# A change to a kernel

A Trainium2 kernel in raw Bass. Each change is traced through the code before it is run; then its result is given, and at the end why.

## The inputs

From the reference program:

~~~python
D_MODEL = 2048
BATCH = 1
SEQ = 256
DEPTH = 1
N_META = 16
CHUNK = 64
NORM_EPS = 1e-6
NEG_BIG = -1e30
F_FLOOR = 1e-12
BRANCH_WIDTH = 1024
N_BRANCH = 3
A_HEADS = 8
A_DK = 128
A_DV = BRANCH_WIDTH // A_HEADS
B_HEADS = 4
B_DQK = 128
B_DV = BRANCH_WIDTH // B_HEADS
B_CONV = 4
C_HEADS = 16
C_DH = BRANCH_WIDTH // C_HEADS
C_DECAY_RANK = 64
C_ICLR_RANK = 64
C_LN_EPS = 64e-5
SPLITS = (
    A_HEADS * A_DK, A_HEADS * A_DK, BRANCH_WIDTH, BRANCH_WIDTH,
    B_HEADS * B_DQK, B_HEADS * B_DQK, BRANCH_WIDTH, BRANCH_WIDTH,
    B_HEADS, B_HEADS, BRANCH_WIDTH,
    BRANCH_WIDTH, BRANCH_WIDTH, BRANCH_WIDTH, C_DECAY_RANK, C_ICLR_RANK,
    BRANCH_WIDTH,
    D_MODEL, D_MODEL, D_MODEL,
)
N_IN = sum(SPLITS)
C_SHIFT_WIDTH = 3 * BRANCH_WIDTH + C_DECAY_RANK + C_ICLR_RANK
_first_inputs = first_inputs
_narrow_inputs = first_inputs
DEPTH_2 = 2
D_MIX = 2 * D_MODEL
EPS = 1e-6
POOL_WIDTH = D_MIX // 4
POOL_WINDOWS = (2, 4, 8, 16)
POOL_GROUP = POOL_WIDTH // 4
def setup_inputs(seed=0):
    out = dict(first_inputs(seed))
    for name, value in second_inputs(seed + 1).items():
        if name != "x":
            out[name + "_2"] = value
    return out
def setup_inputs(seed=0):
    import zlib
    import numpy as np
    out = dict(_drawn_inputs(seed))
    spreads = {}
    factors = {'meta_tokens_2': 8.0,
     'pre_norm_w_2': 6.095,
     'post_norm_w_2': 8.0,
     'pool_scale_2': 8.0,
     'conv_b_2': 64.0,
     'dt_bias_2': 4.188,
     'a_log_2': 15.417,
     'd_skip_2': 64.0,
     'ssd_norm_w_2': 64.0}
    for name, (base, spread) in spreads.items():
        noise = np.random.default_rng([zlib.crc32(name.encode()), seed]).standard_normal(out[name].shape)
        drawn = base * np.exp(spread * noise) if base else spread * noise
        out[name] = jnp.asarray(drawn.astype(out[name].dtype))
    for name, factor in factors.items():
        out[name] = (out[name] * factor).astype(out[name].dtype)
    return out
~~~

## The kernel

This version passes the check below. Parts that the changes do not touch are left out, as marked.

~~~python
from contextlib import ExitStack
import numpy as np
import concourse.bass as bass
from concourse import mybir
ALU = mybir.AluOpType
ACT = mybir.ActivationFunctionType
F32 = mybir.dt.float32
U8 = mybir.dt.uint8
AX_X = mybir.AxisListType.X
P = 128
D = 2048
KT = D // P
SEQ, META = 256, 16
T = SEQ + META
TT = [(0, 128), (128, 128), (256, 16)]
W8 = 8
SLOTS = 4
BLK = 256
# ... lines 19 to 70 left out
def vector_columns(stacks):
    at = {}
    for g, stack in enumerate(stacks):
# ... lines 74 to 76 left out
            row += n
    return at
# ... lines 79 to 85 stand in the diff
    for d in (128, 64):
        rot = d // 4
        half = rot // 2
        inv = np.power(np.float32(500000.0), -(np.arange(half, dtype=np.float32) * np.float32(2.0) / np.float32(rot)))
# ... lines 90 to 103 left out
class Turn:
    def __init__(self):
        self.n = 0
    def go(self, k=1):
        self.n += k
        return self.n
    def now(self, more=0):
        return self.n + more
# ... lines 112 to 115 left out
def build(nc, ins, out):
# ... lines 117 to 119 left out
    with ctx:
# ... lines 121 to 125 left out
        xnT = sb("xnT", [P, KT, T])
        merged = sb("merged", [P, KT, T])
        ring = sb("ring", [P, SLOTS, KT, BLK])
        G = sb("G", [P, 7, W8, T])
# ... lines 130 to 147 left out
        bank = [ctx.enter_context(nc.psum_tensor(f"bank{i}", [P, 512], F32)) for i in range(8)]
        g = [G[:, i] for i in range(7)]
        def flat(a):
            return a.rearrange("p a t -> p (a t)")
        def real(a):
            return a[:, :, META:T]
        S = {name: sem(name) for name in NAMES}
        w_loaded = [S[f"w_loaded{s}"] for s in range(SLOTS)]
        proj_full, proj_free = S["proj_full"], S["proj_free"]
        br_full, br_free = S["br_full"], S["br_free"]
        work_full, work_free = S["work_full"], S["work_free"]
        turn_full, turn_free = S["turn_full"], S["turn_free"]
        count = {e: Counts() for e in ("sp", "pe", "act", "dve", "pool")}
        tiles = {e: count[e]["tiles"] for e in ("sp", "pe", "act", "dve")}
# ... lines 162 to 164 left out
        uses = {"pe": [count["pe"][f"slot{s}"] for s in range(SLOTS)]}
# ... lines 166 to 178 left out
        last_use = [None] * SLOTS
        def slot_load(sp, s, src, k=KT, width=BLK):
            if last_use[s]:
                sp.wait_ge(*last_use[s])
            elif s == 0:
                q = k // 4
                sp.dma_start(ring[:, s, 0:q], src[:, 0:q]).then_inc(S["w_q0"], 16)
                sp.dma_start(ring[:, s, q:2 * q], src[:, q:2 * q]).then_inc(S["w_q1"], 16)
                for i in range(2):
                    sp.dma_start(x_tok[i][:, D // 2:D], x[0, i * P:(i + 1) * P, D // 2:D]).then_inc(S[f"x{i}_in"], 16)
                sp.dma_start(ring[:, s, 2 * q:3 * q], src[:, 2 * q:3 * q]).then_inc(S["w_q2"], 16)
                sp.dma_start(ring[:, s, 3 * q:k], src[:, 3 * q:k]).then_inc(w_loaded[s], 16)
                return
            sp.dma_start(ring[:, s, 0:k, 0:width], src).then_inc(w_loaded[s], 16)
        def section_load(sp, w, col, n):
            wv = w.rearrange("(k p) n -> p k n", p=P)
            t0 = tiles["sp"].go(8 * n) - 8 * n
# ... lines 196 to 207 left out
            last_use[0] = (proj_full, tiles["sp"].go(n))
# ... lines 209 to 212 left out
                last_use[s] = (proj_full, tiles["sp"].go())
            last_use[SLOTS - 1] = (S["st_dve"], units["sp"].go(len(columns)))
        def section_pe(pe, n, rhs, first=0):
# ... lines 216 to 226 left out
        def raw_section_pe(pe, step, second=None):
# ... lines 228 to 260 left out
        def section_act(act, n, dst, function=ACT.Copy, scale=1.0, first=0):
            t0 = tiles["act"].go(8 * n) - 8 * n
            with act.Fori(0, n) as i:
                for j in range(8):
                    act.wait_ge(proj_full, i * 8 + (t0 + j + 1))
                    act.activation(dst[:, bass.ds(i * 8 + j, 1), first:T], bank[j % 2][:, first:T].unsqueeze(1), function,
                                   scale=scale).then_inc(proj_free, 1)
        HALF = KT // 2
        MID = META + P
# ... lines 270 to 277 left out
        def unit_pe(pe, s, lo, x12, x22, x21, x11, skip=0):
            n = units["pe"].go() - 1
            t = tiles["pe"].go(1 + skip) - skip
            own = bank[(t - 1) % 2]
            u = uses["pe"][s].go()
            unit_slots.append((s, u))
            a11, a12, a21_less, a22 = quarters(s)
            s1, s2, s4 = sums
            def product(out_, weights, x, start):
                for k in range(HALF):
                    mm = pe.matmul(out_, weights[:, k, :], x(k), start=(start and k == 0), stop=(k == HALF - 1),
                                   skip_group_check=True)
# ... lines 290 to 310 left out
        def unit_first_act(act, d1, lo):
            n, own = units["act"].now(), bank[tiles["act"].now() % 2]
# ... lines 313 to 343 left out
            v.tensor_tensor(s1, a21, a22, ALU.add).then_inc(S["st_sum"], 1)
            v.drain()
            v.tensor_tensor(s2, s1, a11, ALU.subtract).then_inc(S["st_sum"], 1)
# ... lines 347 to 350 left out
            v.tensor_tensor(a21, a11, a21, ALU.subtract).then_inc(S["st_sum"], 1)
# ... lines 352 to 354 left out
            v.tensor_tensor(s4, a12, s2, ALU.subtract).then_inc(S["st_sum"], 1)
# ... lines 356 to 368 left out
            v.tensor_tensor(d2[:, MID:T], d2[:, MID:T], t5_at[n % 2], ALU.add).then_inc(S["st_dve"], 1)
# ... lines 370 to 393 left out
        def rms_root_act(act, first=0):
# ... lines 395 to 399 left out
        NM = D // BLK // 2
# ... lines 401 to 481 left out
        def plus_one_inverse(v, a):
            v.tensor_scalar(a, a, 1.0, None, ALU.add)
            v.drain()
            v.reciprocal(a, a)
            v.drain()
# ... lines 487 to 649 left out
            v.tensor_tensor(lt, raw, raw, ALU.subtract).then_inc(S["lb_in"], 1)
# ... lines 651 to 1091 left out
        first = flat(hT[:, 4:KT])
# ... lines 1093 to 1286 left out
            def wait():
                act.wait_ge(S["rk_in"], rk["act"]["in"].go())
# ... lines 1289 to 1371 left out
            def full():
                u = work["dve"].go()
                v.wait_ge(work_full, u)
                return wbank(u)
            def acted(n):
                v.wait_ge(S["rk_act"], n)
            def to(name):
                v.drain()
                v.nop().then_inc(S[name], 1)
# ... lines 1381 to 1691 left out
        def block_end_dve(v):
            tiles["dve"].go(KT)
            def accumulate(t):
                v.wait_ge(S["rms_sq"], count["dve"]["rms_sq"].go())
                sq, own, both = squares1[:, t, META:T], acc_own[:, META:T], acc_both[:, META:T]
# ... lines 1697 to 1744 left out
            v.drain()
        LAYERS = 2
# ... lines 1747 to 1753 stand in the diff
        pool_w = flat(wk)[:, 0:2048].rearrange("p (k n) -> p k n", n=256)
        rows = rest[0:32]
# ... lines 1756 to 1777 left out
        TQ = [(0, 16), (16, 128), (144, 128)]
        PT_AT = [0, 400, 272]
        PT_END = 656
        SCORED = [3, 6, 9, 12, 15]
        vtok = tok[:, 0:768].rearrange("p (i c) -> p i c", i=3)
# ... lines 1783 to 1795 stand in the diff
        x12 = flat(rest[:, 4:8])[:, 0:8 * P].rearrange("p (k t) -> p k t", t=P)
        x22 = flat(g[0])[:, 0:8 * P].rearrange("p (k t) -> p k t", t=P)
        x21 = flat(g[0])[:, 8 * P:8 * P + 8 * MID].rearrange("p (k t) -> p k t", t=MID)
        x11 = tok[:, EXPS * T:EXPS * T + 8 * MID].rearrange("p (k t) -> p k t", t=MID)
        unit_cols = [1024 + BLK * u for u in range(12)] + [4096 + BLK * u for u in range(12)] + \
                    [Q2_COL + BLK * u for u in range(4)]
# ... lines 1802 to 1818 left out
        def vec2(name, n, at=0):
            return pv[:, PVC2[name] + at:PVC2[name] + at + n]
        def decay_pieces(m0):
            out = []
            for a, (i, part) in enumerate(COLS):
                t0, n = TT[i]
                p0, p1 = max(t0, m0, PARTS[part][0]), PARTS[part][1]
# ... lines 1826 to 1831 stand in the diff
                    last_use[s] = (proj_full, tiles["sp"].now(2 * s + 2 - 8))
                def cols(c, n):
                    return w2_rows[:, bass.ds(layer * KT, KT), c:c + n]
                def section(c0, n):
                    t0 = tiles["sp"].go(8 * n) - 8 * n
                    for s in range(SLOTS):
                        slot_load(sp, s, cols(c0 + s * BLK, BLK))
                    if n > 1:
                        with sp.Fori(0, n - 1) as i:
                            for s in range(SLOTS):
                                sp.wait_ge(proj_full, i * 8 + (t0 + 2 * s + 2))
                                sp.dma_start(ring[:, s], w2_rows[:, bass.ds(layer * KT, KT),
                                                                 bass.ds(i * (SLOTS * BLK) + (c0 + (SLOTS + s) * BLK), BLK)])\
                                  .then_inc(w_loaded[s], 16)
# ... lines 1846 to 1848 left out
                sp.wait_ge(*last_use[0])
                for at, c0, n in ((0, DT2_COL, 32), (32, IK2_COL + 64, 16), (48, IK2_COL + 64, 16), (64, IK2_COL, 64)):
                    sp.dma_start(ring[:, 0, :, at:at + n], cols(c0, n)).then_inc(w_loaded[0], 16)
                last_use[0] = (proj_full, tiles["sp"].go())
                for u in range(UNITS):
                    s = unit_slot(u)
                    slot_load(sp, s, cols(unit_cols[u], BLK))
                    last_use[s] = (proj_full, tiles["sp"].go(1 + unit_skip(u)))
# ... lines 1857 to 1883 stand in the diff
                      .then_inc(w_loaded[s], 16)
                tiles["sp"].go(16)
        def layers_pool(pool):
            pool.dma_start(meta2, ins["meta_tokens_2"]).then_inc(S["meta2_in"], 16)
            pool.dma_start(tables, ins["rope"]).then_inc(S["rope_in"], 16)
            for layer in range(LAYERS):
                c = count["pool"]
                pool.wait_ge(S["heads_done"], c["heads_done"].go())
                for name, n, at, r in STACKS2:
                    src = ins[name].flatten().rearrange("(r b) -> r b", b=P)
                    pool.dma_start(tok[r:r + n, at:at + P], src[bass.ds(layer * n, n), :]).then_inc(S["p2_in"], 16)
                pool.dma_start(bias2, ins["dt_bias_2"][bass.ds(layer, 1), :].rearrange("a n -> n a")).then_inc(S["p2_in"], 16)
                pool.dma_start(alog2, ins["a_log_2"][bass.ds(layer, 1), :].rearrange("a n -> n a")).then_inc(S["p2_in"], 16)
                pool.dma_start(skips, ins["d_skip_2"][bass.ds(layer, 1), :].to_broadcast([P, 32])).then_inc(S["p2_in"], 16)
                pw = ins["pool_w_2"].rearrange("l g (k p) n -> p (l g k) n", p=P)
                pool.dma_start(pool_w, pw[:, bass.ds(layer * 8, 8), :]).then_inc(S["pw_in"], 16)
                m0 = begin(layer)
                for gr in range(4):
                    group = G[:, 2 + gr // 2, 4 * (gr % 2):4 * (gr % 2) + 4, m0:T]
                    pool.wait_ge(S["sq_done"], c["sq_done"].go())
# ... lines 1904 to 1919 left out
        def layers_pe(pe):
# ... lines 1921 to 1926 left out
            def wait(name, k=1):
                pe.wait_ge(S[name], count["pe"][name].go(k))
# ... lines 1929 to 1932 left out
            def tile(s, c, m, first=0):
                pe.wait_ge(proj_free, tiles["pe"].go())
                b = bank[(tiles["pe"].n - 1) % 2]
                project(b[0:m, first:T], s, c, m, first).then_inc(proj_full, 1)
            def loaded(s, parts=1):
                pe.wait_ge(w_loaded[s], 16 * uses["pe"][s].go(parts))
            for layer in range(LAYERS):
# ... lines 1940 to 1978 left out
                for half in range(2):
# ... lines 1980 to 1985 left out
                    for gr in range(2 * half, 2 * half + 2):
# ... lines 1987 to 1991 left out
                        for pair in range(4):
# ... lines 1993 to 1999 left out
                            wait("b2_pe", 3 if n == 0 else 2)
# ... lines 2001 to 2007 left out
                for s in range(2, SLOTS):
                    loaded(s)
                    for j in range(2):
                        tile(s, j * P, P)
# ... lines 2012 to 2035 stand in the diff
                mm.then_inc(work_full, 1)
                for i, (t0, n) in enumerate(TQ):
                    b = turn()
# ... lines 2039 to 2045 stand in the diff
                        first, second = turn(), turn()
# ... lines 2047 to 2059 stand in the diff
                        s0, sn = TQ[s]
                        for i in range(max(s, queries[0]), 3):
# ... lines 2062 to 2065 left out
                    b = turn()
                    for i in (1, 2):
# ... lines 2068 to 2074 stand in the diff
                        q0 = max(s0, m0)
                        mm = pe.matmul(b[:, q0:T], vtok[0:n, s, (h // 4) * P:(h // 4 + 1) * P],
# ... lines 2077 to 2085 stand in the diff
                        pe.wait_ge(proj_free, tiles["pe"].go())
                        for k in range(W8):
                            mm = pe.matmul(bank[j % 2][:, m0:T], wide[:, s, k, j * P:(j + 1) * P], mix[SUB + k][:, m0:T],
                                           start=(k == 0), stop=(k == W8 - 1))
                        mm.then_inc(proj_full, 1)
                    if s == 2 and layer != LAST:
                        wait("p2_in", 16 * N_P2)
# ... lines 2093 to 2101 left out
                pe.matmul(b[:, m0:T], ones, squares[:, KT - 1, m0:T], start=False, stop=True).then_inc(work_full, 1)
# ... lines 2103 to 2127 left out
        def layers_act(act):
            unit_base = units["act"].now()
            def wait(name, k=1):
                act.wait_ge(S[name], count["act"][name].go(k))
# ... lines 2132 to 2141 left out
            def tile(dst, m, first=0):
                act.wait_ge(proj_full, tiles["act"].go())
                act.activation(dst[:, first:T], bank[(tiles["act"].n - 1) % 2][0:m, first:T], ACT.Copy)\
                   .then_inc(proj_free, 1)
# ... lines 2146 to 2148 left out
            for layer in range(LAYERS):
# ... lines 2150 to 2168 left out
                    act.activation(sigmoid_slot()[:, m0:T], unit_tile(t)[:, m0:T], ACT.Sigmoid).then_inc(S["exp_in"], 1)
                def conv_first(t):
# ... lines 2171 to 2174 left out
                    act.activation(wk[:, t % W8, :], unit_tile(24 + t), ACT.Identity, bias=pv[:, cbias + t:cbias + t + 1],
                                   scale=pv[:, cw + 72 + t:cw + 73 + t]).then_inc(S["conv_out"], 1)
# ... lines 2177 to 2213 left out
                for half in range(2):
# ... lines 2215 to 2219 left out
                    for pair in range(8):
# ... lines 2221 to 2231 left out
                        wait("sq_in")
                        act.activation(G[:, 2 + half, pair, m0:T], G[:, 4 + half, pair, m0:T], ACT.Square).then_inc(S["sq_done"], 1)
                tile(kv_[:, 0, :], P)
                wait("b2_in")
# ... lines 2236 to 2238 left out
                act.activation(r4, r4, ACT.Exp, scale=-0.5)
                done()
                act.activation(kv_[0:64, 4, :], index_key, ACT.Copy)
# ... lines 2242 to 2253 stand in the diff
                        if h >= 2:
# ... lines 2255 to 2276 stand in the diff
                    act.activation(d[:, 272:400], b[:, 272:400], ACT.Copy).then_inc(turn_free, 1)
# ... lines 2278 to 2285 stand in the diff
                    act.activation(squares[:, k, m0:T], xnT[:, k, m0:T], ACT.Square, scale=SQ).then_inc(S["rms_sq"], 1)
                    if k == 12 and layer != LAST:
                        b = turned()
                        act.activation(pv[:], b[:, 0:2 * P], ACT.Copy).then_inc(turn_free, 1)
                rms_root_act(act, m0)
            for q in range(4):
                for i in range(2 if q < 3 else 1):
                    act.wait_ge(S["out_full"], 2 * q + i + 1)
                    act.activation(out_sb[i][:, 512 * q:512 * q + 512], bank[out_banks[2 * q + i]][:, :], ACT.Copy)\
                       .then_inc(S["out_ready"], 1)
        def layers_dve(v):
            def wait(name, k=1):
                v.wait_ge(S[name], count["dve"][name].go(k))
            def full():
                v.wait_ge(work_full, work["dve"].go())
                return wbank(work["dve"].n)
            def to(name):
                v.drain()
                v.nop().then_inc(S[name], 1)
# ... lines 2305 to 2313 left out
            for layer in range(LAYERS):
# ... lines 2315 to 2342 left out
                def gate(t):
                    wait("exp_in")
                    slot = exps[:, (count["dve"]["exp_used"].go() - 1) % EXPS, m0:T]
                    z = unit_tile(t)[:, m0:T]
                    v.tensor_tensor(z, z, slot, ALU.mult).then_inc(S["exp_used"], 1)
# ... lines 2348 to 2406 left out
                def conv_silu(t):
                    wait("exp_in")
                    slot = exps[:, (count["dve"]["exp_used"].go() - 1) % EXPS, :]
                    v.tensor_tensor(unit_tile(24 + t), wk[:, t % W8, :], slot, ALU.mult).then_inc(S["exp_used"], 1)
# ... lines 2411 to 2459 left out
                def rope(n):
                    dst, j, kind = ROPE_TILES[n]
                    r0 = 0 if dst is kv_k or dst is kv_i else m0
                    live, half, cos, sin = (slice(0, 32), 16, cosA, sinA) if kind == "A" else (slice(0, 96), 8, cosI, sinI)
# ... lines 2464 to 2530 left out
                to("b2_in")
                wait("b2_act")
                for k in range(KT):
                    y = G[:, 4 + k // 8, k % 8, m0:T]
# ... lines 2535 to 2541 stand in the diff
                                ALU.mult).then_inc(work_free, 1)
                to("b2_pe")
                v.memset(keep[0:16, 0, 0:16], 0.0)
                to("top_ready")
                for i, (t0, n) in enumerate(TQ):
# ... lines 2547 to 2549 left out
                    for h in range(16):
                        wait("relu_ready")
                        r = scratch[1 + h % 2][:, 0:t0 + n]
                        if h == 0:
                            v.tensor_scalar(acc, r, wcol[:, i, 0:1], None, ALU.mult)
# ... lines 2555 to 2560 stand in the diff
                    for r in range(TOPK // 8):
                        v.max(top8, src)
# ... lines 2563 to 2568 left out
                wait("keep_ready", 3)
                wait("b2_act")
                queries = [i for i in range(3) if TQ[i][0] >= m0]
                for h in range(8):
                    for i in queries:
                        t0, n = TQ[i]
                        p = probs[i][0:n, 0:t0 + n]
                        v.tensor_tensor(p, full()[0:n, 0:t0 + n], keep[0:n, i, 0:t0 + n], ALU.add).then_inc(work_free, 1)
                        v.drain()
                        v.reduce_max(nmax[0:n, i:i + 1], p, AX_X)
# ... lines 2579 to 2584 stand in the diff
                        v.reciprocal(srow[0:n, i:i + 1], srow[0:n, i:i + 1])
                        v.drain()
# ... lines 2587 to 2601 stand in the diff
                    to("b2_in")
                    if k:
                        wait("rms_sq")
                        sq, own = squares[:, k - 1, m0:T], acc_own[:, m0:T]
# ... lines 2606 to 2636 left out
            last_use[0] = (proj_full, tiles["sp"].go(2))
# ... lines 2638 to 2645 left out
            t0 = tiles["sp"].go(16) - 16
# ... lines 2647 to 2856 left out
~~~

## The check

Each version is built for the chip and then run in the instruction-level simulator with its race detector on. The run must end, and the outputs must be finite and agree with the reference within bounds. A version can fail by a data race, a semaphore race, a deadlock, NaN or inf, wrong values, a read of memory that it has not written, or a refusal by the build. The simulator fills memory that was never written with NaN and refuses most reads of bytes that still belong to an earlier tile. The race detector takes semaphore waits and drains, with what follows from them, as order. Queue order serves between TensorE's matmuls and transposes, except in the row-tile case below; on another engine it does not order a compute instruction's write after an earlier compute instruction's read, whatever the distance. It also counts as data races, when nothing orders them, two engines on one PSUM bank and 32-partition quadrant, reads included; two matmuls from different row tiles of one tiling mode into one bank and quadrant; and two Pool instructions in which different Q7 cores both read or both write the same 16 partitions, the cores being counted from each operand's start partition. A wait on an engine's compute instruction covers its earlier compute instructions. Most reads of SBUF or PSUM bytes last written under another tensor's name are refused, padding included.

## Change 1, to the kernel above

~~~diff
--- before.py
+++ after.py
@@ -79,7 +79,7 @@
 NAMES = [f"w_loaded{s}" for s in range(SLOTS)] + """
 proj_full proj_free br_full br_free work_full work_free turn_full turn_free heads_done merge_done meta_sq meta_h
 const_in stack_in stack_zero w_q0 w_q1 w_q2 x0_half x1_half warm_in gain_in gain_turned gain_ready row_full x0_in x1_in m_in eye_in levels_in x_sq x_rstd diag_ready x_back bias_in vectors_turned vectors_ready rms_sq rms_acc rms_rstd rows_in xn_ready raw_in seam_out h_tile out_tile out_full out_last y_tile y_ready
-lb_in lb_exp tok_ready hg_exp hg_in hg_m ml_act ml_in ml_pe rk_act rk_in rk_pe rk_tok rk_free ups_in exp_in exp_used conv_in conv_out sq_in sq_done sq_sum meta2_in p2_in pw_in rope_in ssd_done act_pe score_ready score_masked top_ready keep_ready relu_ready relu_used hg_q hg_f hg_ln hg_z ml_first ml_conv ml_sig ml_z st_full st_act st_dve st_sum st_turned b2_act b2_in b2_pe out_ready out_done
+lb_in lb_exp tok_ready hg_exp hg_in hg_m ml_act ml_in ml_pe rk_act rk_in rk_pe rk_tok rk_free ups_in exp_in exp_used conv_in conv_out sq_in sq_done sq_sum meta2_in p2_in pw_in rope_in ssd_done act_pe score_ready score_masked top_ready keep_ready relu_ready relu_used hg_q hg_f hg_ln hg_z ml_first ml_conv ml_sig ml_z so_full so_act so_sum so_dve st_full st_act st_dve st_sum st_turned b2_act b2_in b2_pe out_ready out_done
 """.split()
 def rope_tables():
     out = []
@@ -1747,7 +1747,7 @@
         w2_rows = ins["w_in_2"].rearrange("l (k p) n -> p (l k) n", p=P)
         w2_out = ins["w_out_2"].rearrange("l (k p) n -> p (l k) n", p=P)
         mix = [merged[:, k] for k in range(8)] + [G[:, 4 + k // 8, k % 8] for k in range(16)] + \
-              [G[:, 2, k] for k in range(8)]
+              [G[:, 1, k] for k in range(8)]
         SUB = 2 * KT - W8
         PVC2 = vector_columns(PV2)
         y_pool, rest = merged[:, 0:8], merged[:, 8:16]
@@ -1783,13 +1783,35 @@
         probs = [tok[:, 768 + T * i:768 + T * (i + 1)] for i in range(3)]
         probsT = [tok[:, 1600 + PT_END * i:1600 + PT_END * (i + 1)] for i in range(2)]
         q_, iq_, kv_ = g[1], g[0], g[6]
-        attn, a_gate = g[2], rest
+        attn, a_gate = g[1], rest
         kv_k, kv_i, iw_row, index_key = kv_[:, 0:2], kv_[:, 4:5], cs_two[32:48, 1, :], cs_two[64:P, 1, :]
         ROPE_TILES = [(q_, j, "A") for j in range(8)] + [(iq_, j, "I") for j in range(8)] + \
                      [(kv_k, 0, "A"), (kv_k, 1, "A"), (kv_i, 0, "I")]
         EARLY = 2
-        squares = G[:, 0:2].rearrange("p a b t -> p (a b) t")
+        squares = G[:, 2:4].rearrange("p a b t -> p (a b) t")
         out_sb = [flat(G[:, 2 + i])[:, 0:D] for i in range(2)]
+        OUTS = D // BLK
+        THIRD = SUB // 2
+        OUT_MM = 7 * THIRD
+        ring_flat = ring[:].rearrange("p s k c -> p (s k c)")
+        out_w = [ring_flat[:, SUB * BLK * i:SUB * BLK * (i + 1)].rearrange("p (k c) -> p k c", c=BLK) for i in range(2)]
+        out_s = [ring_flat[:, 12288 + THIRD * P * i:12288 + THIRD * P * (i + 1)].rearrange("p (k c) -> p k c", c=P)
+                 for i in range(2)]
+        out_rows = [ring_flat[:, 15360 + 400 * i:15360 + 400 * (i + 1)] for i in range(2)]
+        out_turned = G[:, 2:4].rearrange("p a b t -> p (a b t)")
+        o21, o11 = (out_turned[:, THIRD * MID * i:THIRD * MID * (i + 1)].rearrange("p (k t) -> p k t", t=MID) for i in range(2))
+        o22_parts = [out_turned[:, 2 * THIRD * MID:2 * THIRD * MID + 7 * P].rearrange("p (k t) -> p k t", t=P),
+                     flat(g[6])[:, 5 * T:5 * T + 5 * P].rearrange("p (k t) -> p k t", t=P)]
+        def o22(k):
+            return o22_parts[0][:, k, :] if k < 7 else o22_parts[1][:, k - 7, :]
+        def out_quarters(u):
+            w = out_w[u % 2]
+            return w[:, 0:THIRD, 0:P], w[:, THIRD:SUB, 0:P], w[:, 0:THIRD, P:2 * P], w[:, THIRD:SUB, P:2 * P]
+        def out_temps(u):
+            r = out_rows[u % 2]
+            return r[:, 0:MID], r[:, MID:MID + P], r[:, MID + P:MID + 2 * P]
+        def head_unit(h):
+            return (h + 7) // 2 if h % 2 else (h + 8) // 2
         UNITS = 28
         EXPS = 4
         POOL_V = g[6]
@@ -1826,6 +1848,7 @@
                 if p1 > p0:
                     out.append((a, n, SSD_AT[i] + p0 - t0, p0, p1))
             return out
+        out_loads = []
         def layers_load(sp):
             for layer in range(LAYERS):
                 for s in range(SLOTS):
@@ -1857,27 +1880,24 @@
                 last_use[SLOTS - 1] = (S["st_dve"], units["sp"].go(UNITS))
                 section(AG2_COL + 1024, 1)
                 section(AG2_COL, 1)
-                for half in range(2):
-                    n = KT if half == 0 else SUB - KT
-                    slot_load(sp, half, w2_out[:, bass.ds(layer * (2 * KT) + half * KT, n), 0:BLK], k=n)
+                def out_load(u):
+                    sp.dma_start(out_w[u % 2], w2_out[:, bass.ds(layer * (2 * KT), SUB), u * BLK:(u + 1) * BLK])\
+                      .then_inc(w_loaded[2 * (u % 2)], 16)
+                sp.wait_ge(*last_use[0])
+                sp.wait_ge(*last_use[1])
+                out_load(0)
                 for s in range(2, SLOTS):
                     slot_load(sp, s, cols(K2_COL + (s - 2) * BLK, BLK))
                     last_use[s] = (proj_full, tiles["sp"].go(2))
-                t0 = tiles["sp"].go(16) - 16
-                for half in range(2):
-                    n = KT if half == 0 else SUB - KT
-                    slot_load(sp, 2 + half, w2_out[:, bass.ds(layer * (2 * KT) + half * KT, n), BLK:2 * BLK], k=n)
-                with sp.Fori(0, NM - 1) as i:
-                    for c in range(2):
-                        sp.wait_ge(proj_full, i * 4 + (t0 + 2 * c + 2))
-                        for half in range(2):
-                            n = KT if half == 0 else SUB - KT
-                            sp.dma_start(ring[:, 2 * c + half, 0:n],
-                                         w2_out[:, bass.ds(layer * (2 * KT) + half * KT, n),
-                                                bass.ds(i * (2 * BLK) + (2 + c) * BLK, BLK)])\
-                              .then_inc(w_loaded[2 * c + half], 16)
-                for s in range(SLOTS):
-                    last_use[s] = (proj_full, t0 + (12 + 2 * (s // 2) + 2))
+                sp.wait_ge(*last_use[2])
+                out_load(1)
+                t0 = tiles["sp"].go(OUTS) - OUTS
+                for u in range(2, OUTS):
+                    sp.wait_ge(proj_full, t0 + u - 1)
+                    out_load(u)
+                last_use[0] = (proj_full, t0 + OUTS - 1)
+                last_use[1] = last_use[2] = (proj_full, t0 + OUTS)
+                last_use[3] = (S["so_dve"], OUTS * (layer + 1))
                 for s in range(SLOTS):
                     sp.wait_ge(*last_use[s])
                     sp.dma_start(wide[:, s], w2_out[:, bass.ds(layer * (2 * KT) + SUB, W8), 2 * BLK * s:2 * BLK * (s + 1)])\
@@ -2012,24 +2032,68 @@
                         if s == 2 and j == 0:
                             group_sums(3)
                 made = [0]
+                def out_product(u, i, k):
+                    n, (a11, a12, a21_less, a22) = OUTS * layer + u, out_quarters(u)
+                    if i == k == 0:
+                        pe.wait_ge(w_loaded[2 * (u % 2)], 16 * uses["pe"][2 * (u % 2)].go())
+                        out_loads.append((2 * (u % 2), uses["pe"][2 * (u % 2)].n))
+                        pe.wait_ge(proj_free, tiles["pe"].go())
+                        if n:
+                            pe.wait_ge(S["so_act"], 6 * n)
+                    t = tiles["pe"].n
+                    own, other = bank[(t - 1) % 2], bank[t % 2]
+                    end = k == THIRD - 1
+                    if i == 0:
+                        if u == 0 and k >= W8:
+                            wait("ssd_done")
+                        mm = pe.matmul(own[:, m0:MID], a11[:, k, :], mix[k][:, m0:MID], start=(k == 0), stop=end,
+                                       skip_group_check=True)
+                    if i == 1:
+                        if k == 0:
+                            pe.wait_ge(proj_free, t + 1)
+                        if u == 0:
+                            wait("ssd_done")
+                        mm = pe.matmul(other[:, m0:MID], a12[:, k, :], mix[THIRD + k][:, m0:MID], start=(k == 0), stop=end,
+                                       skip_group_check=True)
+                    if i == 2:
+                        if k == 0:
+                            if u == 0:
+                                wait("st_turned")
+                            pe.wait_ge(S["so_act"], 6 * n + 1)
+                            pe.wait_ge(S["so_sum"], 4 * n + 2)
+                        mm = pe.matmul(own[:, META:MID], out_s[1][:, k, :], o22(k), start=False, stop=end, skip_group_check=True)
+                    if i == 3:
+                        if k == 0:
+                            pe.wait_ge(S["so_act"], 6 * n + 2)
+                        mm = pe.matmul(other[:, MID:T], out_s[0][:, k, :], mix[k][:, MID:T], start=(k == 0), stop=end,
+                                       skip_group_check=True)
+                    if i == 4:
+                        if k == 0:
+                            pe.wait_ge(S["so_act"], 6 * n + 3)
+                            pe.wait_ge(S["so_sum"], 4 * n + 3)
+                        mm = pe.matmul(own[:, m0:MID], a21_less[:, k, :], o21[:, k, m0:MID], start=False, stop=end,
+                                       skip_group_check=True)
+                    if i == 5:
+                        if k == 0:
+                            pe.wait_ge(S["so_act"], 6 * n + 4)
+                            pe.wait_ge(S["so_sum"], 4 * n + 4)
+                        mm = pe.matmul(other[:, MID:T], a12[:, k, :], mix[THIRD + k][:, MID:T], start=False, stop=end,
+                                       skip_group_check=True)
+                    if i == 6:
+                        if k == 0:
+                            pe.wait_ge(S["so_act"], 6 * n + 5)
+                        mm = pe.matmul(own[:, m0:MID], a22[:, k, :], o11[:, k, m0:MID], start=False, stop=end,
+                                       skip_group_check=True)
+                    if end and i < 6:
+                        mm.then_inc(S["so_full"], 1)
+                    if end and i == 6:
+                        mm.then_inc(proj_full, 1)
                 def output_products(n):
                     for m in range(made[0], made[0] + n):
-                        t, k = m // SUB, m % SUB
-                        c, j = 2 * (t // 2 % 2), t % 2
-                        if k == 0:
-                            if j == 0:
-                                loaded(c)
-                                loaded(c + 1)
-                            pe.wait_ge(proj_free, tiles["pe"].go())
-                        if t == 0 and k >= W8:
-                            wait("ssd_done")
-                        mm = pe.matmul(bank[j][:, m0:T], ring[:, c + k // KT, k % KT, j * P:(j + 1) * P], mix[k][:, m0:T],
-                                       start=(k == 0), stop=(k == SUB - 1))
-                        if k == SUB - 1:
-                            mm.then_inc(proj_full, 1)
+                        out_product(m // OUT_MM, m % OUT_MM // THIRD, m % THIRD)
                     made[0] += n
                 pe.wait_ge(proj_free, tiles["pe"].now(2))
-                output_products(4 * W8)
+                output_products(56)
                 b = use()
                 for i, (t0, n) in enumerate(TQ[1:]):
                     mm = pe.transpose(b[:, 16 * i:16 * i + 16], iw_row[:, t0:t0 + n], eye[32:48, 32:48])
@@ -2039,7 +2103,7 @@
                     for j in range(2):
                         mm = pe.transpose(b[0:n, j * P:(j + 1) * P], kv_[:, 2 + j, t0:t0 + n], eye)
                     mm.then_inc(turn_full, 1)
-                output_products(EARLY * SUB - 4 * W8)
+                output_products(OUT_MM - 56)
                 wait("b2_pe")
                 for t0, n in TQ[1:]:
                     for pair in range(8):
@@ -2047,13 +2111,13 @@
                         for po, b in ((0, first), (64, second)):
                             pe.matmul(b[:, 0:t0 + n], iq_[po:po + 64, pair, t0:t0 + n], kv_[po:po + 64, 4, 0:t0 + n],
                                       start=True, stop=True).then_inc(turn_full, 1)
-                        output_products(8)
+                        output_products(14)
                 queries = [i for i in range(3) if TQ[i][0] >= m0]
                 for h in range(8):
                     for t0, n in (TQ[i] for i in queries):
                         pe.matmul(use()[0:n, 0:t0 + n], q_[:, h, t0:t0 + n], kv_[:, h // 4, 0:t0 + n], start=True, stop=True)\
                           .then_inc(work_full, 1)
-                    output_products(SUB - 4 + (16 if h == 0 else 0))
+                    output_products(63 if h == 0 else 35)
                     wait("b2_pe")
                     b = turn()
                     for s in (0, 2):
@@ -2068,7 +2132,7 @@
                         q0, qn = TQ[i]
                         mm = pe.transpose(b[:, q0 - 16:q0 - 16 + qn], probs[i][0:qn, 16:144], eye)
                     mm.then_inc(turn_full, 1)
-                    output_products(4)
+                    output_products(7)
                     wait("act_pe")
                     b = use()
                     for s, (s0, n) in enumerate(TQ):
@@ -2077,9 +2141,10 @@
                                        probsT[h % 2][0:n, PT_AT[s] + q0 - s0:PT_AT[s] + T - s0],
                                        start=(s == 0), stop=(s == 2))
                     mm.then_inc(work_full, 1)
-                assert made[0] == KT * SUB
+                assert made[0] == OUTS * OUT_MM
                 wait("b2_pe")
                 pe.wait_ge(proj_free, tiles["pe"].now(2))
+                pe.wait_ge(S["so_act"], 6 * OUTS * (layer + 1))
                 for s in range(SLOTS):
                     loaded(s)
                     for j in range(4):
@@ -2242,12 +2307,39 @@
                 act.activation(kv_[64:P, 4, :], index_key, ACT.Copy)
                 for j in range(1, 4):
                     tile(kv_[:, j, :], P)
-                tile(xnT[:, 0, :], P, m0)
+                copied = [0]
+                def out_copy(u, i):
+                    n, t = OUTS * layer + u, tiles["act"].now()
+                    own, other = bank[t % 2], bank[(t + 1) % 2]
+                    row1, row2, row3 = out_temps(u)
+                    if i < 6:
+                        act.wait_ge(S["so_full"], 6 * n + i + 1)
+                    if i == 0:
+                        act.activation(xnT[:, 2 * u, m0:MID], own[:, m0:MID], ACT.Copy).then_inc(S["so_act"], 1)
+                    if i == 1:
+                        if n >= 2:
+                            act.wait_ge(S["so_dve"], n - 1)
+                        act.activation(row1[:, m0:MID], other[:, m0:MID], ACT.Copy).then_inc(S["so_act"], 1)
+                    if i == 2:
+                        act.activation(xnT[:, 2 * u, MID:T], own[:, META:MID], ACT.Copy).then_inc(S["so_act"], 1)
+                    if i == 3:
+                        act.activation(row2, other[:, MID:T], ACT.Copy).then_inc(S["so_act"], 1)
+                    if i == 4:
+                        act.activation(xnT[:, 2 * u + 1, MID:T], own[:, META:MID], ACT.Copy).then_inc(S["so_act"], 1)
+                    if i == 5:
+                        act.activation(row3, other[:, MID:T], ACT.Copy).then_inc(S["so_act"], 1)
+                    if i == 6:
+                        act.wait_ge(proj_full, tiles["act"].go())
+                        act.activation(xnT[:, 2 * u + 1, m0:MID], own[:, m0:MID], ACT.Copy).then_inc(proj_free, 1)
+                def out_copies(products):
+                    while (copied[0] + 1) * THIRD <= products:
+                        out_copy(copied[0] // 7, copied[0] % 7)
+                        copied[0] += 1
+                out_copies(56)
                 for i, (t0, n) in enumerate(TQ):
                     b = turned()
                     act.activation(vtok[0:n, i, :], b[0:n, 0:256], ACT.Copy).then_inc(turn_free, 1)
-                k = EARLY - 1
-                tile(xnT[:, k, :], P, m0)
+                out_copies(OUT_MM)
                 for i, (t0, n) in enumerate(TQ[1:]):
                     for h in range(16):
                         b = turned()
@@ -2255,22 +2347,23 @@
                             wait("relu_used")
                         act.activation(scratch[1 + h % 2][:, 0:t0 + n], b[:, 0:t0 + n], ACT.Relu).then_inc(turn_free, 1)
                         done("relu_ready")
-                        if h % 2 == 1 and 8 * i + h // 2 + 1 in SCORED:
-                            k += 1
-                            tile(xnT[:, k, :], P, m0)
+                        if h % 2 == 1:
+                            out_copies(OUT_MM + 14 * (8 * i + h // 2 + 1))
                     wait("relu_used", 2)
-                act.activation(g[3][:, :, m0:T], a_gate[:, :, m0:T], ACT.Exp, scale=-1.0).then_inc(S["b2_act"], 1)
-                k += 1
-                tile(xnT[:, k, :], P, m0)
+                act.activation(a_gate[:, :, m0:T], a_gate[:, :, m0:T], ACT.Silu).then_inc(S["b2_act"], 1)
+                ahead = OUT_MM + 14 * 16
                 queries = [i for i in range(3) if TQ[i][0] >= m0]
                 for h in range(8):
-                    for i in queries:
+                    for at, i in enumerate(queries):
                         t0, n = TQ[i]
+                        out_copies(ahead + 7 + 5 * at)
                         wait("b2_in")
                         p = probs[i][0:n, 0:t0 + n]
                         act.activation(p, p, ACT.Exp, bias=nmax[0:n, i:i + 1], scale=P ** -0.5,
                                        accum_out=srow[0:n, i:i + 1])
                         done()
+                    ahead += 63 if h == 0 else 35
+                    out_copies(ahead)
                     b = turned()
                     d = probsT[h % 2]
                     act.activation(d[0:16, m0:T], b[0:16, m0:T], ACT.Copy)
@@ -2278,8 +2371,8 @@
                     b = turned()
                     act.activation(d[:, 400:PT_END], b[:, 0:256], ACT.Copy).then_inc(turn_free, 1)
                     done("act_pe")
-                    k += 1
-                    tile(xnT[:, k, :], P, m0)
+                    ahead += 7
+                    out_copies(ahead)
                 tiles["act"].go(16)
                 for k in range(KT):
                     wait("b2_in")
@@ -2535,7 +2628,61 @@
                     v.scalar_tensor_tensor(y, y, vec2("ssd_norm_w_2", 1, k), means[:, k // 4, m0:T], ALU.mult, ALU.mult)\
                      .then_inc(S["ssd_done"], 1)
                 v.drain()
+                lower = [merged[:, 0:4], merged[:, 4:8], G[:, 4, 0:4]]
+                upper = [G[:, 4, 4:8], G[:, 5, 0:4], G[:, 5, 4:8]]
+                for r in range(3):
+                    k4 = slice(4 * r, 4 * r + 4)
+                    v.tensor_tensor(o21[:, k4, META:MID], upper[r][:, :, MID:T], lower[r][:, :, MID:T], ALU.subtract)
+                    if m0 == 0:
+                        v.tensor_scalar(o21[:, k4, 0:META], lower[r][:, :, 0:META], -1.0, None, ALU.mult)
+                        v.tensor_copy(o11[:, k4, 0:META], upper[r][:, :, 0:META])
+                v.drain()
+                for r in range(3):
+                    v.tensor_tensor(lower[r][:, :, MID:T], lower[r][:, :, MID:T], lower[r][:, :, META:MID], ALU.subtract)
+                v.drain()
+                v.tensor_tensor(o22_parts[0][:, 0:4, :], upper[0][:, :, MID:T], lower[0][:, :, MID:T], ALU.subtract)
+                v.tensor_tensor(o22_parts[0][:, 4:7, :], upper[1][:, 0:3, MID:T], lower[1][:, 0:3, MID:T], ALU.subtract)
+                v.tensor_tensor(o22_parts[1][:, 0:1, :], upper[1][:, 3:4, MID:T], lower[1][:, 3:4, MID:T], ALU.subtract)
+                v.tensor_tensor(o22_parts[1][:, 1:5, :], upper[2][:, :, MID:T], lower[2][:, :, MID:T], ALU.subtract)
+                v.drain()
+                for r, k0, part, at in ((0, 0, 0, 0), (1, 4, 0, 4), (2, 8, 1, 1)):
+                    n = 3 if r == 1 else 4
+                    v.tensor_tensor(o11[:, k0:k0 + n, META:MID], upper[r][:, 0:n, META:MID], o22_parts[part][:, at:at + n, :],
+                                    ALU.subtract)
+                v.tensor_tensor(o11[:, 7:8, META:MID], upper[1][:, 3:4, META:MID], o22_parts[1][:, 0:1, :], ALU.subtract)
+                to("st_turned")
+                def out_sums12(u):
+                    n, (a11, a12, a21, a22) = OUTS * layer + u, out_quarters(u)
+                    slot, load = out_loads[n]
+                    v.wait_ge(w_loaded[slot], 16 * load)
+                    if u:
+                        v.wait_ge(S["so_full"], 6 * (n - 1) + 4)
+                    v.tensor_tensor(out_s[0], a21, a22, ALU.add).then_inc(S["so_sum"], 1)
+                    v.drain()
+                def out_sum2(u):
+                    a11, a12, a21, a22 = out_quarters(u)
+                    v.tensor_tensor(out_s[1], out_s[0], a11, ALU.subtract).then_inc(S["so_sum"], 1)
+                    v.drain()
+                def out_sum3(u):
+                    a11, a12, a21, a22 = out_quarters(u)
+                    v.tensor_tensor(a21, a11, a21, ALU.subtract).then_inc(S["so_sum"], 1)
+                    v.drain()
+                def out_sum4(u):
+                    n, (a11, a12, a21, a22) = OUTS * layer + u, out_quarters(u)
+                    v.wait_ge(S["so_full"], 6 * n + 2)
+                    v.tensor_tensor(a12, a12, out_s[1], ALU.subtract).then_inc(S["so_sum"], 1)
+                def out_ends(u):
+                    n, (row1, row2, row3) = OUTS * layer + u, out_temps(u)
+                    v.wait_ge(S["so_act"], 6 * n + 6)
+                    first, second = xnT[:, 2 * u], xnT[:, 2 * u + 1]
+                    v.tensor_tensor(first[:, m0:MID], first[:, m0:MID], row1[:, m0:MID], ALU.add)
+                    v.tensor_tensor(first[:, MID:T], first[:, MID:T], row3, ALU.add)
+                    v.tensor_tensor(second[:, MID:T], second[:, MID:T], row2, ALU.add).then_inc(S["so_dve"], 1)
                 in_g(4)
+                out_sums12(0)
+                out_sum2(0)
+                out_sum3(0)
+                out_sum4(0)
                 for n in range(16, len(ROPE_TILES)):
                     rope(n)
                 v.tensor_scalar(wcol[:, 1:3, :], full()[:, 0:32].rearrange("p (i h) -> p i h", i=2), IDX_SCALE, None,
@@ -2555,6 +2702,36 @@
                         else:
                             v.scalar_tensor_tensor(acc, r, wcol[:, i, h:h + 1], acc, ALU.mult, ALU.add)
                         to("relu_used")
+                        if h % 2:
+                            pair = 8 * (i - 1) + h // 2
+                            if pair == 1:
+                                out_ends(0)
+                                out_sums12(1)
+                            if pair == 2:
+                                out_sum2(1)
+                                out_sum3(1)
+                            if pair == 3:
+                                out_sum4(1)
+                            if pair == 5:
+                                out_sums12(2)
+                            if pair == 6:
+                                out_sum2(2)
+                            if pair == 7:
+                                out_sum3(2)
+                            if pair == 8:
+                                out_sum4(2)
+                            if pair == 9:
+                                out_ends(1)
+                            if pair == 11:
+                                out_sums12(3)
+                            if pair == 12:
+                                out_sum2(3)
+                            if pair == 13:
+                                out_sum3(3)
+                            if pair == 14:
+                                out_sum4(3)
+                            if pair == 15:
+                                out_ends(2)
                     v.nop().then_inc(S["score_ready"], 1)
                     wait("score_masked")
                     src = acc
@@ -2579,6 +2756,9 @@
                         v.drain()
                         v.tensor_scalar(nmax[0:n, i:i + 1], nmax[0:n, i:i + 1], -float(P) ** -0.5, None, ALU.mult)
                         to("b2_in")
+                    if h == 0:
+                        out_sums12(4)
+                        out_sum2(4)
                     for i in queries:
                         t0, n = TQ[i]
                         wait("b2_act")
@@ -2587,15 +2767,20 @@
                         p = probs[i][0:n, 0:t0 + n]
                         v.tensor_scalar(p, p, srow[0:n, i:i + 1], None, ALU.mult)
                     to("b2_pe")
-                    gate = g[3][:, h, m0:T]
-                    plus_one_inverse(v, gate)
-                    v.tensor_tensor(gate, gate, a_gate[:, h, m0:T], ALU.mult)
-                    v.drain()
-                    v.tensor_tensor(attn[:, h, m0:T], full()[:, m0:T], gate, ALU.mult).then_inc(work_free, 1)
+                    u = head_unit(h)
+                    if h % 2 and u + 1 < OUTS:
+                        out_sums12(u + 1)
+                        out_sum2(u + 1)
+                    if h % 2 == 0:
+                        out_sum3(u)
+                        out_sum4(u)
+                        out_ends(u - 1)
+                    v.tensor_tensor(attn[:, h, m0:T], full()[:, m0:T], a_gate[:, h, m0:T], ALU.mult).then_inc(work_free, 1)
                 to("b2_pe")
+                out_ends(OUTS - 1)
                 v.tensor_copy(gpost, vec2("post_norm_w_2", 16))
                 to("heads_done")
-                tiles["dve"].go(16)
+                tiles["dve"].go(OUTS)
                 for k in range(KT):
                     v.wait_ge(proj_full, tiles["dve"].go())
                     v.tensor_tensor(xnT[:, k, m0:T], xnT[:, k, m0:T], bank[k % 2][:, m0:T], ALU.add).then_inc(proj_free, 1)
~~~

### Trace

1. Hunks in order.
 - NAMES gains `so_full so_act so_sum so_dve`.
 - `mix` tail and `attn` move from `G[:, 2]` to `G[:, 1]`; `squares` moves to `G[:, 2:4]`.
 - New ring views: `out_w`, `out_s`, `out_rows`. New operands `o21`, `o11`, `o22` in `G[:, 2:4]` and `g[6]`.
 - `layers_load`: eight `out_load` DMAs on `w_loaded[0]`/`w_loaded[2]` replace the 16-tile loop.
 - PE: `out_product` makes 7 products per unit over two banks; the interleaving counts become 56, 28, 14, 63/35 and 7.
 - ACT: `out_copy`/`out_copies`; the gate becomes one in-place Silu.
 - DVE: operand differences, then weight sums `out_sums12`, `out_sum2`, `out_sum3`, `out_sum4`, and `out_ends`, placed by pair and by head.

2. Sizes. `SUB` = 2*16-8 = 24, `THIRD` = 12, `OUT_MM` = 84, `OUTS` = 8, so 672 matmuls. The calls give 56 + 28 + 16*14 + (63+7) + 7*(35+7) = 56+28+224+70+294 = 672. The assert holds. A ring partition has 4*16*256 = 16384 floats: `out_w` fills 0 to 12288, `out_s` 12288 to 15360, and `out_rows` 15360 to 16160 (144+128+128 = 400 each). Everything fits, and `out_s` and `out_rows` lie in slot 3.

3. Is the algebra right? The sums are S1 = a21+a22, S2 = S1-a11, S3 = a11-a21, S4 = a12-S2. On the data side, lower `MID:T` becomes T1, `o22` is T2, `o21` is T3, and `o11` is x21-T2. `own` passes through P1, P1+S2·T2, that plus S3·T3, and that plus a22·o11, which is the lower-left output. `other` holds P2, then P5, then P5+P3. `out_ends` adds row1, row3 and row2 to the matching quarters. The meta columns give a11b-(a11-a21)b+a22b' = a21b+a22b'. The identity is sound.

4. Can accumulation flags lose a partial sum? `own` has one start, at i=0, and the later products use `start=False`. `other` has starts at i=1 and i=3, the second after `so_act` reaches 6n+2, when row1 has been copied. The Trainium skill's PSUM page says a first-matmul flag clears written bits over the whole bank in the quadrants written; no live sum shares the bank at either start. This closes.

5. Bank handover. `t = tiles["pe"].n`; `own` is `bank[(t-1)%2]` and `other` is the bank of tile t-1. Requiring `proj_free` of t frees the bank from tile t-2, and t+1 frees tile t-1's, consistent with the two credits implied by `tile`'s wait and two banks. The previous unit's use of `own` as `other` is released by `so_act` 6n, its sixth copy. ACT takes `bank[t % 2]` before its `go()`, the same bank.

6. Loads. `out_load(u)` waits for `proj_full` t0+u-1, which is the end of unit u-2, the last user of that half. Slot 3 is released by `so_dve` 8*(layer+1), after `out_ends(7)`. DVE's first write of slot 3 follows `in_g(4)`, whose body is left out. Nothing printed contradicts this.

7. First 56 products, unit 0. They cover i=0..3 and eight of i=4. The `ssd_done` waits number 4 at i=0 and 12 at i=1, matching 16 increments. i=2 needs `so_sum` 2 and i=4 needs 3; DVE issues `out_sums12(0)`, `out_sum2(0)` and `out_sum3(0)` before it needs the later score transposes. `out_sum4(0)` needs `so_full` 2, already posted by i=1. ACT's `out_copies(56)` performs four copies. The next 28 finish unit 0, and `so_sum` stands at 4.

8. Can PE's scoring loop run dry of sums? Each pair issues two score matmuls, then `output_products(14)`. Starting from `made` = 84:
 - pair 0: m = 84..97, so unit 1 i=0 (84..95) and two of i=1;
 - pair 1: m = 98..111, so i=1 ends at 107 and i=2 begins at m = 108, since (108-84)//12 = 2 and k = 0.
 At m = 108 the code runs `pe.wait_ge(S["so_sum"], 4 * n + 2)` with n = 1: the value needed is 6.

9. Who raises `so_sum` to 6? On DVE, after odd h, `if pair == 1:` runs `out_ends(0)` and `out_sums12(1)`. Despite its name, `out_sums12` contains only one tensor operation, `out_s[0] = a21 + a22`, with one increment. That brings the count to 5. The sixth is `out_sum2(1)`, under `if pair == 2:`.

10. Can DVE reach pair 2 while PE stands at m = 108? With i = 1, `pair = 8 * (i - 1) + h // 2` equals 2 after h = 5, so h = 4 and h = 5 must first pass `wait("relu_ready")`. ACT raises that for h = 4 only after `turned()`, which needs the score matmul `iq_[po:po + 64, pair, ...]` for pair 2. PE issues that matmul after pair 1's `output_products(14)`, hence after m = 111. PE is held at 108. The Trainium skill's TensorE page says matmuls start and complete in program order, with only weight loads pulled ahead, so the score matmul cannot overtake.

11. Could ACT already hold a surplus score? Scores come two per pair, and pairs 0 and 1 supply h = 0..3 exactly. ACT's `out_copies(84 + 14*2 = 112)` makes nine copies in all, the last being unit 1 i=1, and its waits are met by `so_full`; then ACT stops at `turned()` for h = 4. DVE's skip of i = 0 falls in lines left out, but ACT raises `relu_ready` only for `TQ[1:]`, so any earlier pass would need scores that PE does not send. No line outside `out_sums12`, `out_sum2`, `out_sum3` and `out_sum4` increments `so_sum`. The cycle is PE → DVE → ACT → PE.

12. Is this a misreading of the intended lag? Unit 2 starts at m = 168, pair 6, and its i=2 at m = 192 lies in pair 7 (182..195); `out_sum2(2)` is at pair 6, in time. Unit 3's i=2 at m = 276 lies in pair 13 and `out_sum2(3)` is at pair 12. Unit 1's `out_sum3` at pair 2 precedes i=4 at m = 132 in pair 3, and `out_sum4` at pair 3 precedes i=5 at m = 144 in pair 4. Only unit 1's second sum comes a pair too late.

13. Other places, briefly. `out_s[1]`, read by `out_sum4(u-1)` and rewritten by `out_sum2(u)`, is separated by the drain in `out_sums12(u)`. Row reuse waits for `so_dve` n-1. The `st_turned` count depends on lines left out.

14. Weighing: the arithmetic, banks and buffers hold where printed. The wait at m = 108 of layer 0 can be met on no schedule, because its increment lies behind work that PE issues afterwards. A hang in the first scoring loop, before any output exists, is the forecast.

Verdict before the run: it deadlocks (chance of passing: 4 in 100).

### Result

The version deadlocked.

~~~text
DeadlockException: Deadlock detected!
simulate(): machine quiescent with 22 timeline(s) still parked — deadlock:
  Core 0: DVE waits for ACT, ACT waits for PE, PE waits for DVE.
  The program has branches, so an instruction said to be still to come may never run.
  Core 0: DVE is stuck at I-24412 (TensorScalarPtr, kernel.py:2703): relu_ready (Sem186) is 4 and must be >= 5. ACT I-18446 (Drain, just before kernel.py:2348) would add 1, but comes 2 instructions after I-18444, where ACT is stuck; 59 more instructions would add to it.
  Core 0: ACT is stuck at I-18444 (EventSemaphore, just before kernel.py:2348): turn_full (Sem110) is 66 and must be >= 67. PE I-11371 (Matmult, kernel.py:2112) would add 1, but comes 5 instructions after I-11365, where PE is stuck; 107 more instructions would add to it.
  Core 0: PE is stuck at I-11365 (Matmult, kernel.py:2064): so_sum (Sem198) is 5 and must be >= 6. DVE I-24419 (TensorTensor, kernel.py:2664) would add 1, but comes 4 instructions after I-24412, where DVE is stuck; 58 more instructions woul
~~~

## Trying a fix

Steps 8 to 11 found this. Core 0's PE needs `so_sum` 6 and has 5; ACT needs `turn_full` 67 and has 66; DVE needs `relu_ready` 5 and has 4. The repair must issue `out_sum2(1)` at pair 1; the message's last line is cut.

~~~diff
--- before.py
+++ after.py
@@ -2708,6 +2708,6 @@
                                 out_ends(0)
                                 out_sums12(1)
+                                out_sum2(1)
                             if pair == 2:
-                                out_sum2(1)
                                 out_sum3(1)
                             if pair == 3:
~~~

The sixth `so_sum` now precedes DVE's wait for h = 4, and the drain in `out_sums12(1)` orders its read. The count of increments stays the same. Units 2 and 3 get each sum before PE's pair needs it; unit 4's second sum precedes the Exp waits, and later units repeat every two heads. The main risk is a second fault in code never reached: the in-place Silu, `scratch` overlapping `G[:, 2:4]`, or the layer 1 handover. Chance of passing: 76 in 100.

The patched version passed the check.

The run confirms that issuing the second sum at pair 1 breaks the cycle and that the later units clear every wait; the patched version was not run on a chip. It cures the fault and drops nothing of the change. "must issue `out_sum2(1)` at pair 1" is too strict: by the printed lines pair 0 would serve too, provided that `out_sums12(1)`, whose `out_s[0]` it reads, moves there ahead of it (not run). The forecast guessed at where `scratch` lies, and its writes for h = 0 to 3 had already run.

## Why change 1 failed

The rule comes from the code: an increment that PE needs within a pair's products has to stand on DVE ahead of its wait for the next pair's scores, because PE sends those scores only afterwards. Before the change `output_products` waited on weights, `proj_free` and `ssd_done`, none raised in DVE's scoring loop. A chip would hang too (not run): the skill pages keep matmuls in program order and the VectorE and ScalarE queues strictly FIFO.

The trace in hindsight. The forecast was right, and by the real cause. Steps 8 to 10 decided it and hold: product 108, one increment in `out_sums12(1)`, the next behind h = 5. The recounts agree: 56+28+224+70+294 = 672, nine copies by 112, products 132 and 144 in pairs 3 and 4, 192 in pair 7, 276 in pair 13.

Step 11's doubt about the left-out skip of i = 0 is settled by `so_sum` standing at 5: `out_sums12(1)` at pair 1 had run, after the four scores of pairs 0 and 1, and with i = 0 `pair` would be negative. Step 6 (`in_g(4)`) and step 13 (`st_turned`) rested on left-out lines. The failing run did get past both in layer 0, and the patched version clears them in the simulator in both layers. Step 12's finding that only unit 1's second sum comes too late is borne out: moving that one call was enough.

To carry over. When matmuls are interleaved at fixed counts with another loop and their operands are made on a second engine at loop positions, find the trip in which each wait falls and check that its increment does not need a later trip. Count increments in the helper's body, since `out_sums12` makes only one.
